# A change to a kernel

A Trainium2 kernel in Tile for eight cores. Each change is traced through the code before it is run; then its result is given, and at the end why.

## The inputs

From the reference program:

~~~python
D_MODEL = 2048
BATCH = 1
SEQ = 256
DEPTH = 1
GRID_W = 64
CTX_LEN = 256
MIX_W = D_MODEL
GDN_W = MIX_W // 2
HYENA_W = MIX_W - GDN_W
GDN_HEADS = 8
GDN_HEAD_DIM = GDN_W // GDN_HEADS
GDN_CONV = 5
GDN_CHUNK = 64
HYENA_CONV = 3
HYENA_EMB = 33
HYENA_FILTER_W = 64
HYENA_DECAY_TARGET = 1e-2
HYENA_FAST_PCT = 0.3
HYENA_SLOW_PCT = 1.5
D_FF = ((8 * D_MODEL // 3 + 255) // 256) * 256
EPS = 1e-6
COL_K = 0
COL_V = COL_K + GDN_W
COL_Q = COL_V + GDN_W
COL_BETA = COL_Q + GDN_W
COL_Z = COL_BETA + 4 * GDN_HEADS
COL_HY = COL_Z + GDN_W
IN_COLS = COL_HY + 3 * HYENA_W
kernel_name = "hybrid_gdn_hyena_prefix_dit_block"
~~~

The reference program's inputs, by name, type and shape, before any split over the cores:

~~~text
x: bfloat16 [1, 256, 2048]
c: bfloat16 [1, 2048]
ctx: bfloat16 [1, 256, 2048]
c_ctx: bfloat16 [2048]
w_mod: bfloat16 [1, 2048, 12288]
b_mod: bfloat16 [1, 12288]
norm_pre_mix: bfloat16 [1, 2048]
norm_post_mix: bfloat16 [1, 2048]
norm_pre_ffn: bfloat16 [1, 2048]
norm_post_ffn: bfloat16 [1, 2048]
w_in: bfloat16 [1, 2048, 7200]
conv_qkv: bfloat16 [1, 5, 3072]
a_log: bfloat16 [1, 2, 8]
dt_bias: bfloat16 [1, 2, 8]
gdn_norm: bfloat16 [1, 128]
conv_hy: bfloat16 [1, 3, 3072]
conv_hy_b: bfloat16 [1, 3072]
filt_w1: bfloat16 [1, 33, 64]
filt_b1: bfloat16 [1, 64]
filt_freq1: bfloat16 [1, 64]
filt_w2: bfloat16 [1, 64, 64]
filt_b2: bfloat16 [1, 64]
filt_freq2: bfloat16 [1, 64]
filt_w3: bfloat16 [1, 64, 64]
filt_b3: bfloat16 [1, 64]
filt_freq3: bfloat16 [1, 64]
filt_w4: bfloat16 [1, 64, 2048]
hyena_bias: bfloat16 [1, 1024]
w_out: bfloat16 [1, 2048, 2048]
w_gate: bfloat16 [1, 2048, 5632]
w_up: bfloat16 [1, 2048, 5632]
w_down: bfloat16 [1, 5632, 2048]
~~~

## The kernel

This version passes the check below. Parts that the changes do not touch are left out, as marked.

~~~python
import math
import numpy as np
import concourse.bass as bass
import concourse.tile as tile
from concourse import mybir
_ALL = ("core_a", "core_b", "hbm")
_GROUPS = [list(range(8))]
BF = mybir.dt.bfloat16
F32 = mybir.dt.float32
ACT = mybir.ActivationFunctionType
OP = mybir.AluOpType
AX = mybir.AxisListType
EPS = 1e-6
BIG = 1e30
def input_shard_spec():
    return {
        "w_gate": (None, None, _ALL),
        "w_up": (None, None, _ALL),
        "w_down": (None, _ALL, None),
        "w_out": (None, None, _ALL),
        "a_log": (None, None, _ALL),
        "dt_bias": (None, None, _ALL),
        "filt_b1": (None, None),
    }
def _consts():
# ... lines 26 to 28 left out
    same = (blk[:, None] == blk[None, :]).astype(np.float32)
    le = (i[:, None] <= i[None, :]).astype(np.float32)
    ge = (i[:, None] >= i[None, :]).astype(np.float32)
    half = np.zeros((2, 128, 128), np.float32)
# ... lines 33 to 41 left out
    ident = np.eye(128, dtype=np.float32)
    ka = np.concatenate(
        [ident, same * le, same * ge, same, half[0], half[1]] + tric + big_e + big_t + [idc] + lvl,
        axis=1).astype(ml_dtypes.bfloat16)
    t = np.arange(256)
    ang = 2 * np.pi / 512.0 * np.outer(t + 0.5, t + 0.5)
    cm = np.cos(ang).astype(np.float32).reshape(2, 128, 256).transpose(1, 0, 2).reshape(128, 512)
    sm = np.sin(ang).astype(np.float32).reshape(2, 128, 256).transpose(1, 0, 2).reshape(128, 512)
    kd = np.concatenate([cm, sm], axis=1).astype(ml_dtypes.bfloat16)
    L = 256
# ... lines 52 to 56 left out
    zt = np.ascontiguousarray(z.T)
# ... lines 58 to 60 left out
    win = np.exp(-t01[:, None] * deltas).astype(np.float32)
# ... lines 62 to 70 left out
    return ka, kd, cols, zt, win, np.eye(8, dtype=np.float32)
def kernel(tc, ins, outs):
    nc = tc.nc
    PE, V, A, G, SP = nc.tensor, nc.vector, nc.scalar, nc.gpsimd, nc.sync
    cka, ckd, ccols, czt, cdel, ceye8 = _consts()
    d_ka = nc.inline_tensor(cka, name="c_ka")
    d_kd = nc.inline_tensor(ckd, name="c_kd")
    d_co = nc.inline_tensor(ccols, name="c_co")
    d_zt = nc.inline_tensor(czt, name="c_zt")
# ... lines 80 to 82 left out
    pid = SP.partition_id()
    pid_a = A.partition_id()
    pid_g = G.partition_id()
    DEP = mybir.DependencyInfo(mybir.DependencyClass.Sync, mybir.DependencyReason.DATA)
    def after(inst, dep):
        tc.add_manual_dep(inst.ins, dep.ins.name, DEP, reason="pace")
    from contextlib import ExitStack
    st = ExitStack()
    with st:
        st.enter_context(tc.manual_schedule(engines={mybir.EngineType.PE}))
        cp = st.enter_context(tc.sbuf_pool(name="cp", bufs=1))
        wk = st.enter_context(tc.sbuf_pool(name="wk", bufs=2))
        pp = st.enter_context(tc.psum_pool(name="pp", bufs=8))
        def S(shape, dt=BF, name=None, tag=None, bufs=None):
            return cp.tile(shape, dt, name=name, tag=tag or name, bufs=bufs)
        def P(shape, dt=F32, name="ps"):
            return pp.tile(shape, dt, name=name, tag="ps", bufs=5)
        def P2(shape, dt=F32, name="ps2"):
            return pp.tile(shape, dt, name=name, tag="pj", bufs=3)
        def flat(ap):
            return ap.rearrange("p a b -> p (a b)")
        cc = S([128, 2, 16], name="cc")
        SP.dma_start(out=cc[:, 0, :], in_=ins["c"][0, :].rearrange("(p k) -> p k", k=16))
        SP.dma_start(out=cc[:, 1, :], in_=ins["c_ctx"][:].rearrange("(p k) -> p k", k=16))
        ka = S([128, cka.shape[1]], BF, name="ka")
        A.dma_start(out=ka[:, 0:128], in_=d_ka[:, 0:128])
        rows = S([16, 128], BF, name="rows")
        rowb = S([29, 128], BF, name="rowb")
        for t in range(2):
            A.dma_start(out=rows[6 * t:6 * t + 6, :],
                        in_=ins["b_mod"][0].rearrange("(s c) -> s c", s=6)[:, bass.ds(pid_a * 256 + 128 * t, 128)])
        A.dma_start(out=rows[12:14, :], in_=ins["norm_pre_mix"][0, bass.ds(pid_a * 256, 256)].rearrange("(a b) -> a b", a=2))
        A.dma_start(out=rows[14:16, :], in_=ins["norm_pre_ffn"][0, bass.ds(pid_a * 256, 256)].rearrange("(a b) -> a b", a=2))
        wmod = ins["w_mod"][0].rearrange("(p k) c -> p k c", k=16)
        big = []
        def bigload(out_, in_, depth=3):
            d = SP.dma_start(out=out_, in_=in_)
            if len(big) >= depth:
                after(d, big[-depth])
            big.append(d)
            return d
        wm = []
        def load_wm(j):
            w = S([128, 16, 256], name="wm%d" % j, tag="wm8", bufs=3)
            for k in range(2):
                bigload(w[:, 8 * k:8 * k + 8, :], wmod[:, 8 * k:8 * k + 8, bass.ds(pid * 256 + 2048 * j, 256)])
            wm.append(w)
        load_wm(0)
        load_wm(1)
        win = ins["w_in"][0].rearrange("(k p) c -> p k c", p=128)
        wb = S([128, 16, 32], name="wb")
        bigload(wb[:], win[:, :, 3072:3104])
        ct = S([128, 2, 2048], name="ct")
        xt = S([128, 2, 2048], name="xt")
        for m in range(2):
            bigload(ct[:, m, :], ins["ctx"][0, m * 128:(m + 1) * 128, :])
        bigload(ka[:, 128:], d_ka[:, 128:])
        ident = ka[:, 0:128]
        b_trif, b_trib, b_same = ka[:, 128:256], ka[:, 256:384], ka[:, 384:512]
        b_tric = ka[:, 768:896].rearrange("p (d c) -> p d c", d=2)
        big_e = ka[:, 896:1024].rearrange("p (d c) -> p d c", d=2)
        big_t = ka[:, 1024:1152].rearrange("p (d c) -> p d c", d=2)
        idc = ka[:, 1152:1216]
        lvl = ka[:, 1216:1600].rearrange("p (l c) -> p l c", l=6)
        for j in range(3):
            A.dma_start(out=rowb[5 * j:5 * j + 5, :], in_=ins["conv_qkv"][0, :, bass.ds(pid_a * 128 + 1024 * j, 128)])
        for j in range(3):
            A.dma_start(out=rowb[15 + 3 * j:18 + 3 * j, :], in_=ins["conv_hy"][0, :, bass.ds(pid_a * 128 + 1024 * j, 128)])
        A.dma_start(out=rowb[24:27, :], in_=ins["conv_hy_b"][0].rearrange("(j c) -> j c", j=3)[:, bass.ds(pid_a * 128, 128)])
        A.dma_start(out=rowb[27:28, :], in_=ins["hyena_bias"][0:1, bass.ds(pid_a * 128, 128)])
        A.dma_start(out=rowb[28:29, :], in_=ins["gdn_norm"][0:1, :])
        frt = S([6, 64], BF, name="frt")
        for j, nme in enumerate(("filt_b1", "filt_freq1", "filt_b2", "filt_freq2", "filt_b3", "filt_freq3")):
            G.dma_start(out=frt[j:j + 1, :], in_=ins[nme][0:1, :])
        zt = S([33, 256], F32, name="zt")
        fw1 = S([33, 64], BF, name="fw1")
        fw2 = S([64, 64], BF, name="fw2")
        fw3 = S([64, 64], BF, name="fw3")
        fw4 = S([64, 2, 128], BF, name="fw4")
        G.dma_start(out=zt[:], in_=d_zt[:, :])
        G.dma_start(out=fw1[:], in_=ins["filt_w1"][0])
        G.dma_start(out=fw2[:], in_=ins["filt_w2"][0])
        G.dma_start(out=fw3[:], in_=ins["filt_w3"][0])
        fw1f = S([33, 64], F32, name="fw1f")
        fw2f = S([64, 64], F32, name="fw2f")
        fw3f = S([64, 64], F32, name="fw3f")
        fw4f = S([64, 256], F32, name="fw4f")
        G.tensor_copy(fw1f[:], fw1[:])
        G.tensor_copy(fw2f[:], fw2[:])
        G.tensor_copy(fw3f[:], fw3[:])
        mhalf = S([128, 8], F32, name="mhalf")
        epst = S([128, 1], F32, name="epst")
        G.memset(mhalf[:], -0.5)
        G.memset(epst[:], EPS)
        G.dma_start(out=fw4[:], in_=ins["filt_w4"][0].rearrange("k (j c) -> k j c", j=2)[:, :, bass.ds(pid_g * 128, 128)])
        onehot = S([128, 8], F32, name="onehot")
        G.dma_start(out=onehot[:], in_=d_eye[bass.ds(pid_g, 1), :].partition_broadcast(128))
        gal = S([128, 2, 2], BF, name="gal")
        G.dma_start(out=gal[:, 0, :], in_=ins["a_log"][:, :, 0].partition_broadcast(128))
        G.dma_start(out=gal[:, 1, :], in_=ins["dt_bias"][:, :, 0].partition_broadcast(128))
        co = S([128, 6], F32, name="co")
        G.dma_start(out=co[:], in_=d_co[:, :])
        fwin = S([128, 2, 128], F32, name="fwin")
        G.dma_start(out=fwin[:], in_=d_del.rearrange("(m p) c -> p m c", p=128)[:, :, bass.ds(pid_g * 128, 128)])
        G.tensor_copy(fw4f[:], flat(fw4[:]))
        cosw, sinw, nsinw = [[co[:, 2 * j:2 * j + 1], co[:, 2 * j + 1:2 * j + 2]] for j in range(3)]
        csl = S([128, 16, 2], BF, name="csl")
        A.activation(csl[:].rearrange("p k v -> p v k"), cc[:], ACT.Silu)
        kf = S([128, 768], F32, name="kf")
        G.tensor_copy(kf[:, 0:640], ka[:, 128:768])
        trif, trib, same = kf[:, 0:128], kf[:, 128:256], kf[:, 256:384]
        half = [kf[:, 384:512], kf[:, 512:640]]
        fps = P([64, 6], BF, "fps")
        PE.transpose(fps[:], frt[:], ident[0:6, 0:6])
        fcol = S([64, 6], F32, name="fcol")
        V.tensor_copy(fcol[:], fps[:])
        fcur = [zt]
        lsins = []
        def flayer(li):
            w = (fw1f, fw2f, fw3f)[li]
            cur = fcur[-1]
            fp = P([64, 256], F32, "fp")
            PE.matmul(fp[:], w[:], cur[:], start=True, stop=True)
            arg = wk.tile([64, 256], F32, name="farg", bufs=1)
            V.tensor_scalar(arg[:], fp[:], fcol[:, 2 * li:2 * li + 1], fcol[:, 2 * li + 1:2 * li + 2], OP.add, OP.mult)
            V.tensor_scalar(arg[:], arg[:], 1.0 / (2 * math.pi), None, OP.mult)
            rnd = wk.tile([64, 256], F32, name="frnd", bufs=1)
            V.tensor_scalar(rnd[:], arg[:], 12582912.0, -12582912.0, OP.add, OP.add)
            V.tensor_tensor(arg[:], arg[:], rnd[:], OP.subtract)
            V.tensor_scalar(arg[:], arg[:], 0.4999999, -0.4999999, OP.min, OP.max)
            nxt = S([64, 256], F32, name="fh%d" % li)
            lsins.append(A.activation(nxt[:], arg[:], ACT.Sin, scale=2 * math.pi))
            fcur.append(nxt)
        flayer(0)
        rps = P([128, 16], BF, "rps")
        PE.transpose(rps[:], rows[:], ident[0:16, 0:16])
        rm = S([128, 16], F32, name="rm")
        V.tensor_copy(rm[:], rps[:])
        def rsqrt(dst, src, mul, add, n):
            V.tensor_scalar(dst, src, mul, add, OP.mult, OP.add)
            return G.tensor_tensor(dst, dst, mhalf[:, 0:n], OP.pow)
        mps = P([128, 4, 2], F32, "mps")
        for t in range(4):
            for k in range(16):
                PE.matmul(mps[:, t, :], wm[t // 2][:, k, (t % 2) * 128:(t % 2 + 1) * 128], csl[:, k, :], start=(k == 0), stop=(k == 15))
        flayer(1)
        modm = S([128, 2, 4], F32, name="modm")
        for t in range(2):
            V.tensor_scalar(modm[:, t, 2:4], mps[:, t, :], rm[:, 6 * t:6 * t + 1], None, OP.add)
            V.tensor_scalar(modm[:, t, 0:2], mps[:, 2 + t, :], rm[:, 6 * t + 1:6 * t + 2], 1.0, OP.add, OP.add)
            lastm = V.tensor_scalar(modm[:, t, 0:2], modm[:, t, 0:2], rm[:, 12 + t:13 + t], None, OP.mult)
        modall = S([128, 8, 8], F32, name="modall")
        def gather(dst, src):
            with tc.collective(replica_groups=_GROUPS, shared_outs=[dst], sems=1) as c_:
                (recv,) = c_.sems
                inc = c_.remote_dma_broadcast_einops(dst, src, remote_sem=recv, repeat="R p f -> S p R f")
                c_.wait_inc(recv, inc, acquire=[dst])
                return c_.last_trigger
        gather(modall[:], flat(modm[:]))
        flayer(2)
        rqs = P([128, 29], BF, "rqs")
        PE.transpose(rqs[:], rowb[:], ident[0:29, 0:29])
        rc = S([128, 29], F32, name="rc")
        V.tensor_copy(rc[:], rqs[:])
        win = ins["w_in"][0].rearrange("(k p) c -> p k c", p=128)
        for m in range(2):
            d = bigload(xt[:, m, :], ins["x"][0, m * 128:(m + 1) * 128, :])
            if m == 0:
                after(d, lastm)
        wcol = {}
        wq = S([128, 7, 16, 128], name="wq", tag="WQ")
        for nme, base in (("k", 0), ("v", 1024), ("q", 2048), ("vh", 4128 + 2048), ("x1", 4128 + 1024), ("x0", 4128), ("z", 3104)):
            w = wq[:, len(wcol)]
            bigload(w, win[:, :, bass.ds(pid * 128 + base, 128)])
            wcol[nme] = w
            if nme == "k":
                kd = S([128, ckd.shape[1]], BF, name="kd")
                A.dma_start(out=kd[:], in_=d_kd[:, :])
                cm = kd[:, 0:512].rearrange("p (a f) -> p a f", a=2)
                sm = kd[:, 512:1024].rearrange("p (a f) -> p a f", a=2)
        rbc = S([128, 4, 256], BF, name="rbc")
        G.dma_start(out=rbc[:, 0:2, :], in_=ins["b_mod"][0:1].rearrange("o (s c) -> o s c", s=6)[:, 2:6:3, bass.ds(pid_g * 256, 256)].partition_broadcast(128))
        G.dma_start(out=rbc[:, 2, :], in_=ins["norm_post_mix"][0:1, bass.ds(pid_g * 256, 256)].partition_broadcast(128))
        G.dma_start(out=rbc[:, 3, :], in_=ins["norm_post_ffn"][0:1, bass.ds(pid_g * 256, 256)].partition_broadcast(128))
        hT = S([128, 16, 512], name="hT")
        rr = S([128, 4], F32, name="rr")
        ssq = S([128, 4], F32, name="ssq")
        pows = []
        def layernorm(si, src):
            for m in range(2):
                i = 2 * si + m
                if m == 0:
                    junk = hT[:, 0:8, 256 * si:256 * si + 256]
                    A.activation(junk, src[:, m, :].rearrange("p (a b) -> p a b", b=256), ACT.Square, accum_out=ssq[:, i:i + 1])
                else:
                    junk = hT[:, 8:16, 256 * si:256 * si + 256]
                    sv = src[:, m, :].rearrange("p (a b) -> p a b", b=256)
                    V.scalar_tensor_tensor(junk, sv, 1.0, sv, OP.mult, OP.mult, accum_out=ssq[:, i:i + 1])
            i = 2 * si
            pows.append(rsqrt(rr[:, i:i + 2], ssq[:, i:i + 2], 1.0 / 2048, EPS, 2))
            dr = []
            for m in range(2):
                d_ = wk.tile([128, 128], BF, name="drr", bufs=4)
                V.tensor_scalar(d_[:], ident, rr[:, i + m:i + m + 1], None, OP.mult)
                dr.append(d_)
            vi = 1 - si
            for k2 in range(8):
                tp = P([128, 2, 256], F32, "tp")
                for kk_ in range(2):
                    k = 2 * k2 + kk_
                    for m in range(2):
                        PE.matmul(tp[:, kk_, m * 128:(m + 1) * 128], src[:, m, k * 128:(k + 1) * 128], dr[m][:], start=True, stop=True)
                for kk_ in range(2):
                    sl = slice(4 * kk_ + vi, 4 * kk_ + vi + 1)
                    sl2 = slice(4 * kk_ + 2 + vi, 4 * kk_ + 3 + vi)
                    dst = hT[:, 2 * k2 + kk_, 256 * si:256 * si + 256]
                    if kk_ == 0:
                        A.activation(dst, tp[:, kk_, :], ACT.Identity, scale=modall[:, k2, sl], bias=modall[:, k2, sl2])
                    else:
                        V.tensor_scalar(dst, tp[:, kk_, :], modall[:, k2, sl], modall[:, k2, sl2], OP.mult, OP.add)
                yield
        ones_b = S([128, 128], BF, name="ones_b")
# ... lines 305 to 326 left out
        G.memset(ATb[:], 0.0)
        def hs(h):
            return slice(64 * h, 64 * h + 64)
        idb = idc.unsqueeze(1).to_broadcast([128, 4, 64])
        def lvm(l):
            return lvl[:, l, :].unsqueeze(1).to_broadcast([128, 4, 64])
        def prod(L, Rr):
            o = P([128, 4, 64], F32, "np")
            for sy in range(4):
                for h in range(2):
                    PE.matmul(o[hs(h), sy, :], L[hs(h), sy, :], Rr[hs(h), sy, :], start=True, stop=True)
            return o
        res = {}
        def proj(nme, si, pad, key):
            pj = P2([128, 256], F32, "pj")
            for k in range(16):
                PE.matmul(pj[:], wcol[nme][:, k, :], hT[:, k, 256 * si:256 * si + 256], start=(k == 0), stop=(k == 15))
                if k in (3, 7, 11):
                    yield
            if pad is None:
                res[key] = pj
            else:
                pb = wk.tile([128, 256 + 2 * pad], BF, name="pb%d" % pad, bufs=3)
                G.memset(pb[:, 0:pad], 0.0)
                G.memset(pb[:, 256 + pad:256 + 2 * pad], 0.0)
                A.copy(pb[:, pad:pad + 256], pj[:])
                res[key] = pb
            yield
        def conv(pb, d0, n):
            cv = P2([128, 256], F32, "cv")
            for i in range(n):
                PE.matmul(cv[:], dg[:, d0 + i, :], pb[:, i:i + 256], start=(i == 0), stop=(i == n - 1))
            return cv
        def silu(dst, src):
            xc = wk.tile([128, 256], F32, name="sil_x")
            sg_ = wk.tile([128, 256], F32, name="sil_s")
            V.tensor_scalar(xc[:], src, -40.0, None, OP.max)
            A.activation(sg_[:], xc[:], ACT.Exp, scale=-1.0)
            A.activation(sg_[:], sg_[:], ACT.Ln, bias=1.0)
            A.activation(sg_[:], sg_[:], ACT.Exp, scale=-1.0)
            V.tensor_tensor(dst, xc[:], sg_[:], OP.mult)
        def unit(dst, raw, scale, bias):
            sq = wk.tile([128, 256], BF, name="un_q")
            V.tensor_tensor(sq[:], raw, raw, OP.mult)
            yield
            sp = P([128, 256], F32, "un_p")
            PE.matmul(sp[:], ones_b[:], sq[:], start=True, stop=True)
            rs = wk.tile([128, 256], F32, name="un_r")
            A.activation(rs[:], sp[:], ACT.Ln, scale=scale, bias=bias)
            A.activation(rs[:], rs[:], ACT.Exp, scale=-0.5)
            V.tensor_tensor(dst, raw, rs[:], OP.mult)
            yield
# ... lines 379 to 383 left out
        def stream(s):
# ... lines 385 to 416 left out
            kraw = wk.tile([128, 256], BF, name="kraw")
            silu(kraw[:], ck[:])
            dif = S([128, 2, 2, 64], F32, name="dif%d" % s)
            E = S([128, 2, 2, 64], BF, name="E%d" % s)
            V.tensor_tensor(dif[:], rp[:], g["gc"][:].unsqueeze(3).to_broadcast([128, 2, 2, 64]), OP.subtract)
            dm = wk.tile([128, 2, 2, 64], F32, name="dm", tag="un_r")
# ... lines 423 to 439 left out
            if s == 1:
                ET = g["ET"] = S([128, 2, 2, 64], BF, name="ET")
                dm = wk.tile([128, 2, 2, 64], F32, name="dm", tag="un_r")
# ... lines 443 to 448 left out
            vraw = wk.tile([128, 256], BF, name="vraw")
# ... lines 450 to 456 left out
            X = S([128, 4, 64], BF, name="X%d" % s)
            V.tensor_tensor(X[:].rearrange("p (d m) c -> p d m c", d=2), kk[:].unsqueeze(1).to_broadcast([128, 2, 2, 64]), E[:], OP.mult)
            T = wk.tile([128, 4, 64], BF, name="T%d" % s)
# ... lines 460 to 466 left out
            XT = S([128, 4, 64], BF, name="XT%d" % s)
            A.copy(XT[:], xp[:])
            TT = wk.tile([128, 4, 64], BF, name="TT%d" % s)
            V.tensor_tensor(TT[:], XT[:], lvm(0), OP.mult)
            V.tensor_tensor(TT[:], TT[:], idb, OP.add)
            XM = S([128, 4, 4, 64], BF, name="XM%d" % s)
# ... lines 473 to 476 left out
            for lv in range(1, 6):
                Z = wk.tile([128, 4, 64], BF, name="Z%d" % s)
# ... lines 479 to 496 left out
                if lv < 5:
                    o2 = prod(TT, Z)
                    Tn = wk.tile([128, 4, 64], BF, name="T%d" % s)
                    V.tensor_tensor(Tn[:], o2[:], T[:], OP.add)
                    o3 = prod(Z, TT)
                    TTn = wk.tile([128, 4, 64], BF, name="TT%d" % s)
                    V.tensor_tensor(TTn[:], o3[:], TT[:], OP.add)
                    TT, T = TTn, Tn
# ... lines 505 to 545 left out
            for n in range(4):
                for d in range(2):
# ... lines 548 to 551 left out
                    if n < steps:
                        ps = sps[h][:, n // 2, d, :]
                        Sn = wk.tile([128, 128], BF, name="Sn%d" % d, bufs=3)
# ... lines 555 to 563 left out
        def queries():
            yield from proj("q", 1, 2, "q")
            cq = conv(res["q"], 10, 5)
            qraw = wk.tile([128, 256], BF, name="kraw")
# ... lines 568 to 577 left out
            for m in range(2):
                for h in range(2):
                    c0 = m * 128 + h * 64
                    PE.matmul(kq[hs(h), m, :], kT[1][:, c0:c0 + 64], qTn[:, c0:c0 + 64], start=True, stop=True)
            for h in range(2):
                V.tensor_tensor(ATb[hs(h), :, 64 * h:64 * h + 64].rearrange("p (d m) c -> p d m c", d=2),
                                kq[hs(h)].unsqueeze(1).to_broadcast([64, 2, 2, 64]), gt[1]["ET"][hs(h)], OP.mult)
            tq = P([128, 2, 128], BF, "tq")
            for m in range(2):
                PE.transpose(tq[:, m, :], qTn[:, m * 128:(m + 1) * 128], ident)
            yield
            qd = S([128, 2, 2, 128], BF, name="qd")
# ... lines 590 to 594 left out
            for d in range(2):
                for m in range(2):
                    PE.transpose(tqd[:, d * 2 + m, :], qd[:, d, m, :], ident)
            qT = res["qT"] = S([128, 6, 128], BF, name="qT")
            A.copy(qT[:, 2:6, :], tqd[:])
            yield
        pm = S([128, 2, 2, 128], BF, name="pm")
        for m in range(2):
            fp = P([128, 2, 128], F32, "fp4")
            PE.matmul(flat(fp[:]), fcur[-1][:, m * 128:(m + 1) * 128], fw4f[:], start=True, stop=True)
            fb = wk.tile([128, 2, 128], F32, name="ffb", tag="farg", bufs=1)
            V.tensor_tensor(fb[:], fp[:], fwin[:, m, :].unsqueeze(1).to_broadcast([128, 2, 128]), OP.mult)
            if m == 0:
                V.memset(fb[0:1, 1, :], 0.0)
            G.tensor_tensor(pm[:, m, 0, :], fb[:, 0, :], fb[:, 1, :], OP.add)
            G.tensor_tensor(pm[:, m, 1, :], fb[:, 1, :], fb[:, 0, :], OP.subtract)
        Kr = S([128, 2, 128], F32, name="Kr")
        Ki = S([128, 2, 128], F32, name="Ki")
        for f in range(2):
            tC = P([128, 2, 128], F32, "tC")
            tS = P([128, 2, 128], F32, "tS")
            for m in range(2):
                PE.matmul(flat(tC[:]), cm[:, m, f * 128:(f + 1) * 128], flat(pm[:, m]), start=(m == 0), stop=(m == 1))
            for m in range(2):
                PE.matmul(flat(tS[:]), sm[:, m, f * 128:(f + 1) * 128], flat(pm[:, m]), start=(m == 0), stop=(m == 1))
            V.tensor_scalar(Kr[:, f, :], tC[:, 0, :], cosw[f], None, OP.mult)
            V.scalar_tensor_tensor(Kr[:, f, :], tS[:, 0, :], sinw[f], Kr[:, f, :], OP.mult, OP.add)
            V.tensor_scalar(Ki[:, f, :], tS[:, 1, :], cosw[f], None, OP.mult)
            V.scalar_tensor_tensor(Ki[:, f, :], tC[:, 1, :], nsinw[f], Ki[:, f, :], OP.mult, OP.add)
        def hyena():
            yield from proj("vh", 1, 1, "vh")
            yield from proj("x1", 1, 1, "x1")
            vcp = conv(res["vh"], 21, 3)
            x1c = conv(res["x1"], 18, 3)
            x1s = S([128, 256], F32, name="x1s", tag="fh2")
            A.activation(x1s[:], x1c[:], ACT.Identity, bias=rc[:, 25:26])
            uh = S([128, 256], BF, name="uh")
            V.scalar_tensor_tensor(uh[:], vcp[:], rc[:, 26:27], x1s[:], OP.add, OP.mult)
            yield
            yield from proj("x0", 1, 1, "x0")
            up = P([128, 2, 128], BF, "up")
            for m in range(2):
                PE.transpose(up[:, m, :], uh[:, m * 128:(m + 1) * 128], ident)
            ut = S([128, 2, 128], BF, name="ut")
            A.copy(ut[:], up[:])
            yield
            x0c = conv(res["x0"], 15, 3)
            x0s = S([128, 256], F32, name="x0s", tag="pm")
            A.activation(x0s[:], x0c[:], ACT.Identity, bias=rc[:, 24:25])
            yield
            uc = P2([128, 2, 128], F32, "uc")
            us = P2([128, 2, 128], F32, "us")
            for dst, mat in ((uc, cm), (us, sm)):
                for f in range(2):
                    for m in range(2):
                        PE.matmul(dst[:, f, :], mat[:, m, f * 128:(f + 1) * 128], ut[:, m, :], start=(m == 0), stop=(m == 1))
                yield
            t1 = S([128, 2, 128], F32, name="t1", tag="fh0")
            t2 = S([128, 2, 128], F32, name="t2", tag="fh1")
            Yr = S([128, 2, 128], BF, name="Yr")
            Yn = S([128, 2, 128], BF, name="Yn")
            V.tensor_tensor(t1[:], uc[:], Kr[:], OP.mult)
            V.tensor_tensor(t2[:], us[:], Ki[:], OP.mult)
            G.tensor_tensor(Yr[:], t1[:], t2[:], OP.add)
            t3 = S([128, 2, 128], F32, name="t3", tag="zt")
            t4 = S([128, 2, 128], F32, name="t4", tag="fw4f")
            V.tensor_tensor(t3[:], us[:], Kr[:], OP.mult)
            V.tensor_tensor(t4[:], uc[:], Ki[:], OP.mult)
            G.tensor_tensor(Yn[:], t3[:], t4[:], OP.subtract)
            yield
            yield from proj("z", 1, None, "z")
            zs = res["zs"] = S([128, 256], BF, name="zs")
            silu(zs[:], res["z"][:])
            yp = P2([128, 256], F32, "yp")
            for f in range(2):
                PE.matmul(yp[:], Yr[:, f, :], cm[:, f, :], start=(f == 0), stop=False)
            for f in range(2):
                PE.matmul(yp[:], Yn[:, f, :], sm[:, f, :], start=False, stop=(f == 1))
            yt = S([128, 256], F32, name="yt", tag="wbm")
            V.scalar_tensor_tensor(yt[:], uh[:], rc[:, 27:28], yp[:], OP.mult, OP.add)
            ym = S([128, 256], BF, name="ym")
            V.tensor_tensor(ym[:], yt[:], x0s[:], OP.mult)
            yall = res["yall"] = S([128, 8, 256], BF, name="yall")
            gather(yall[:], ym[:])
            yield
        def run(gen, n=1):
            for _ in range(n):
                try:
                    next(gen)
                except StopIteration:
                    return False
            return True
# ... lines 687 to 698 left out
        C, X_, Q, H = stream(0), stream(1), queries(), hyena()
# ... lines 700 to 712 left out
        for k in range(2):
            bigload(w5[:, 8 * k:8 * k + 8, :], wmod[:, 8 * k:8 * k + 8, bass.ds(pid * 256 + 2048 * 5, 256)])
        wm.append(w5)
        wout = S([128, 16, 256], name="wout", tag="ct")
        wosrc = ins["w_out"][0].rearrange("(k p) c -> p k c", p=128)
        for k in (1, 0):
            bigload(wout[:, 8 * k:8 * k + 8, :], wosrc[:, 8 * k:8 * k + 8, :])
        xres = S([128, 2, 256], name="xres")
        bigload(xres[:], ins["x"][0].rearrange("(m p) c -> p m c", p=128)[:, :, bass.ds(pid * 256, 256)])
        wg = S([128, 16, 640], name="wg")
        wu = S([128, 16, 768], name="wu", tag="WQ")
        gsrc = ins["w_gate"][0].rearrange("(k p) c -> p k c", p=128)
        usrc = ins["w_up"][0].rearrange("(k p) c -> p k c", p=128)
        for k4 in range(4):
            ks = slice(4 * k4, 4 * k4 + 4)
            bigload(wg[:, ks, :], gsrc[:, ks, 64:704])
        bigload(wu[:, :, 0:64], gsrc[:, :, 0:64])
        for k4 in range(4):
            ks = slice(4 * k4, 4 * k4 + 4)
            bigload(wu[:, ks, 64:768], usrc[:, ks, :])
        wdh = S([128, 4, 2048], name="wdh", tag="hT")
        dsrc = ins["w_down"][0]
        wd = [wdh[:, j] for j in range(4)]
        for j in range(4):
            bigload(wd[j], dsrc[64 + 128 * j:192 + 128 * j, :])
        wdx = S([128, 2, 2048], name="wdx", tag="wm8", bufs=3)
        wd += [wdx[:, 0], wdx[:, 1]]
        bigload(wd[4], dsrc[64 + 512:192 + 512, :])
        bigload(wd[5][0:64], dsrc[0:64, :])
        oss = S([128, 2], F32, name="oss")
        orr = S([128, 2], F32, name="orr")
        for m in range(2):
            oj = wk.tile([128, 128], BF, name="oj")
            A.activation(oj[:], pos[:, m, :], ACT.Square, accum_out=oss[:, m:m + 1])
        rsqrt(orr[:], oss[:], 1.0 / 128, EPS, 2)
        op_ = P([128, 256], BF, "op_")
        for m in range(2):
            on = wk.tile([128, 128], BF, name="on")
            V.tensor_scalar(on[:], pos[:, m, :], orr[:, m:m + 1], None, OP.mult)
            PE.transpose(op_[:, m * 128:(m + 1) * 128], on[:], ident)
        om = S([128, 256], BF, name="om")
        V.scalar_tensor_tensor(om[:], op_[:], rc[:, 28:29], zs[:], OP.mult, OP.mult)
        oall = S([128, 8, 256], BF, name="oall", tag="dg")
        gather(oall[:], om[:])
        grow = S([128, 2, 256], F32, name="grow", tag="nG1")
        def gmod(i):
            gp = P2([128, 256], F32, "gp")
            for k in range(16):
                PE.matmul(gp[:], csl[:, k, 0:1].to_broadcast([128, 128]), wm[2 + 3 * i][:, k, :], start=(k == 0), stop=(k == 15))
            V.tensor_tensor(grow[:, i, :], gp[:], rbc[:, i, :], OP.add)
            G.tensor_tensor(grow[:, i, :], grow[:, i, :], rbc[:, 2 + i, :], OP.mult)
        gmod(0)
        fps2 = P2([128, 4], F32, "fps2")
# ... lines 766 to 775 left out
        for m in range(2):
            j0 = wk.tile([128, 256], F32, name="j1", tag="sil_x")
# ... lines 778 to 784 left out
        for m in range(2):
            pw = pws[0][:, m, :]
            j1 = wk.tile([128, 256], F32, name="j1", tag="sil_x")
            A.activation(j1[:], pw, ACT.Square, accum_out=st3[:, m, 0:1])
            V.tensor_tensor(u[:, m, :], pw, grow[:, 0, :], OP.mult)
            j2 = wk.tile([128, 256], F32, name="frnd", bufs=1)
            V.scalar_tensor_tensor(j2[:], u[:, m, :], 1.0, xres[:, m, :], OP.mult, OP.mult, accum_out=st3[:, m, 1:2])
            j3 = wk.tile([128, 256], F32, name="j1", tag="sil_x")
# ... lines 793 to 799 left out
        r2 = S([128, 2], F32, name="r2")
        rsqrt(r1[:], sums[:, :, 0], 1.0 / 2048, EPS, 2)
        q1 = S([128, 2], F32, name="q1")
        V.tensor_tensor(q1[:], r1[:], sums[:, :, 2], OP.mult)
        V.scalar_tensor_tensor(q1[:], sums[:, :, 1], 2.0, q1[:], OP.mult, OP.add)
        V.tensor_tensor(q1[:], q1[:], r1[:], OP.mult)
        V.tensor_tensor(q1[:], q1[:], sums[:, :, 3], OP.add)
        rsqrt(r2[:], q1[:], 1.0 / 2048, EPS, 2)
        sres = S([128, 2, 256], F32, name="sres", tag="XM1")
        hpre = S([128, 2, 256], BF, name="hpre", tag="KB0")
# ... lines 810 to 813 left out
        for t in range(2):
            for m in range(2):
                PE.transpose(hp[:, t, m * 128:(m + 1) * 128], hpre[:, m, t * 128:(t + 1) * 128], ident)
        h2 = S([128, 2, 256], BF, name="h2", tag="KB1")
        for t in range(2):
            V.tensor_scalar(h2[:, t, :], hp[:, t, :], fmod[:, 2 * t + 1:2 * t + 2], fmod[:, 2 * t:2 * t + 1], OP.mult, OP.add)
        h2all = S([128, 8, 512], BF, name="h2all", tag="wm8", bufs=3)
        gather(h2all[:], h2[:].rearrange("p a b -> p (a b)"))
        ff = S([128, 6, 256], BF, name="ff", tag="kf")
        for j in range(6):
            pg = P2([128, 2, 256], F32, "pg")
            for i in range(2 if j < 5 else 1):
                for k in range(16):
                    if j == 5:
                        w = wu[:, k, 0:128]
                    elif i == 0:
                        w = wg[:, k, 128 * j:128 * j + 128]
                    else:
                        w = wu[:, k, 128 + 128 * j:256 + 128 * j]
                    PE.matmul(pg[:, i, :], w, h2all[:, k // 2, (k % 2) * 256:(k % 2) * 256 + 256], start=(k == 0), stop=(k == 15))
            sg = wk.tile([128, 256], BF, name="sg")
            if j < 5:
                A.activation(sg[:], pg[:, 0, :], ACT.Silu)
                V.tensor_tensor(ff[:, j, :], pg[:, 1, :], sg[:], OP.mult)
            else:
                A.activation(sg[0:64, :], pg[0:64, 0, :], ACT.Silu)
                V.tensor_tensor(ff[0:64, j, :], pg[64:128, 0, :], sg[0:64, :], OP.mult)
# ... lines 841 to 847 left out
        om_ = S([128, 2, 256], BF, name="outm", tag="UW0")
        oa = S([128, 2, 8, 256], BF, name="oa", tag="wm8", bufs=3)
        def down(m, nb):
            pdp = P2([128, 512], F32, "pdp")
            for j in range(6):
                M = 128 if j < 5 else 64
                PE.matmul(pdp[:], ff[0:M, j, m * 128:(m + 1) * 128], wd[j][0:M, nb * 512:(nb + 1) * 512], start=(j == 0), stop=(j == 5))
            dst = flat(pdA[:, m, 2 * nb:2 * nb + 2, :])
            if nb % 2 == 0:
                A.copy(dst, pdp[:])
            else:
                V.tensor_copy(dst, pdp[:])
        def exchange(m):
            rd = rdA[m]
            with tc.collective(replica_groups=_GROUPS, shared_outs=[rd[:]], sems=1) as c_:
                (recv,) = c_.sems
                inc = c_.remote_dma_broadcast_einops(rd[:], pdA[:, m], remote_sem=recv, rearrange="R p S f -> S p R f")
                c_.wait_inc(recv, inc, acquire=[rd[:]])
        def total(m):
            ps_ = P([128, 256], F32, "fs")
            for r in range(8):
                PE.matmul(ps_[:], ident, rdA[m][:, r, :], start=(r == 0), stop=(r == 7))
            j4 = wk.tile([128, 256], F32, name="j1", tag="sil_x")
            A.activation(j4[:], ps_[:], ACT.Square, accum_out=fst[:, m:m + 1])
            V.tensor_tensor(vf[:, m, :], ps_[:], grow[:, 1, :], OP.mult)
            gather(fall[:, m, :].unsqueeze(2), fst[:, m:m + 1])
        def finish(m):
            V.tensor_reduce(fsum[:, m:m + 1], fall[:, m, :], AX.X, OP.add)
            rsqrt(r3[:, m:m + 1], fsum[:, m:m + 1], 1.0 / 2048, EPS, 1)
            V.scalar_tensor_tensor(om_[:, m, :], vf[:, m, :], r3[:, m:m + 1], sres[:, m, :], OP.mult, OP.add)
            gather(oa[:, m], om_[:, m, :])
            (SP, A)[m].dma_start(out=out[0, m * 128:(m + 1) * 128, :].rearrange("p (r c) -> p r c", r=8), in_=oa[:, m])
# ... lines 880 to 892 left out
~~~

## The check

Each version is built for the chip and then run in the instruction-level simulator with its race detector on. The run must end, and the outputs must be finite and agree with the reference within bounds. A version can fail by a data race, a semaphore race, a deadlock, NaN or inf, wrong values, a read of memory that it has not written, or a refusal by the build. The simulator fills memory that was never written with NaN and refuses most reads of bytes that still belong to an earlier tile. Tile gives a tile its slot at its first write; tiles of one tag take their slots in the order in which the code first writes them, while other ready work may be reordered; a deadlock over slots is found when the kernel is built.

## Change 1, to the kernel above

~~~diff
--- before.py
+++ after.py
@@ -106,6 +106,12 @@
         SP.dma_start(out=cc[:, 1, :], in_=ins["c_ctx"][:].rearrange("(p k) -> p k", k=16))
         ka = S([128, cka.shape[1]], BF, name="ka")
         A.dma_start(out=ka[:, 0:128], in_=d_ka[:, 0:128])
+        zt = S([33, 256], F32, name="zt")
+        fw1 = S([33, 64], BF, name="fw1")
+        fw2 = S([64, 64], BF, name="fw2")
+        fw3 = S([64, 64], BF, name="fw3")
+        A.dma_start(out=zt[:], in_=d_zt[:, :])
+        A.dma_start(out=fw1[:], in_=ins["filt_w1"][0])
         rows = S([16, 128], BF, name="rows")
         rowb = S([29, 128], BF, name="rowb")
         for t in range(2):
@@ -136,7 +142,6 @@
         xt = S([128, 2, 2048], name="xt")
         for m in range(2):
             bigload(ct[:, m, :], ins["ctx"][0, m * 128:(m + 1) * 128, :])
-        bigload(ka[:, 128:], d_ka[:, 128:])
         ident = ka[:, 0:128]
         b_trif, b_trib, b_same = ka[:, 128:256], ka[:, 256:384], ka[:, 384:512]
         b_tric = ka[:, 768:896].rearrange("p (d c) -> p d c", d=2)
@@ -154,22 +159,16 @@
         frt = S([6, 64], BF, name="frt")
         for j, nme in enumerate(("filt_b1", "filt_freq1", "filt_b2", "filt_freq2", "filt_b3", "filt_freq3")):
             G.dma_start(out=frt[j:j + 1, :], in_=ins[nme][0:1, :])
-        zt = S([33, 256], F32, name="zt")
-        fw1 = S([33, 64], BF, name="fw1")
-        fw2 = S([64, 64], BF, name="fw2")
-        fw3 = S([64, 64], BF, name="fw3")
         fw4 = S([64, 2, 128], BF, name="fw4")
-        G.dma_start(out=zt[:], in_=d_zt[:, :])
-        G.dma_start(out=fw1[:], in_=ins["filt_w1"][0])
         G.dma_start(out=fw2[:], in_=ins["filt_w2"][0])
         G.dma_start(out=fw3[:], in_=ins["filt_w3"][0])
         fw1f = S([33, 64], F32, name="fw1f")
         fw2f = S([64, 64], F32, name="fw2f")
         fw3f = S([64, 64], F32, name="fw3f")
         fw4f = S([64, 256], F32, name="fw4f")
-        G.tensor_copy(fw1f[:], fw1[:])
-        G.tensor_copy(fw2f[:], fw2[:])
-        G.tensor_copy(fw3f[:], fw3[:])
+        V.tensor_copy(fw1f[:], fw1[:])
+        V.tensor_copy(fw2f[:], fw2[:])
+        V.tensor_copy(fw3f[:], fw3[:])
         mhalf = S([128, 8], F32, name="mhalf")
         epst = S([128, 1], F32, name="epst")
         G.memset(mhalf[:], -0.5)
@@ -188,10 +187,6 @@
         cosw, sinw, nsinw = [[co[:, 2 * j:2 * j + 1], co[:, 2 * j + 1:2 * j + 2]] for j in range(3)]
         csl = S([128, 16, 2], BF, name="csl")
         A.activation(csl[:].rearrange("p k v -> p v k"), cc[:], ACT.Silu)
-        kf = S([128, 768], F32, name="kf")
-        G.tensor_copy(kf[:, 0:640], ka[:, 128:768])
-        trif, trib, same = kf[:, 0:128], kf[:, 128:256], kf[:, 256:384]
-        half = [kf[:, 384:512], kf[:, 512:640]]
         fps = P([64, 6], BF, "fps")
         PE.transpose(fps[:], frt[:], ident[0:6, 0:6])
         fcol = S([64, 6], F32, name="fcol")
@@ -214,6 +209,7 @@
             lsins.append(A.activation(nxt[:], arg[:], ACT.Sin, scale=2 * math.pi))
             fcur.append(nxt)
         flayer(0)
+        flayer(1)
         rps = P([128, 16], BF, "rps")
         PE.transpose(rps[:], rows[:], ident[0:16, 0:16])
         rm = S([128, 16], F32, name="rm")
@@ -221,11 +217,11 @@
         def rsqrt(dst, src, mul, add, n):
             V.tensor_scalar(dst, src, mul, add, OP.mult, OP.add)
             return G.tensor_tensor(dst, dst, mhalf[:, 0:n], OP.pow)
+        flayer(2)
         mps = P([128, 4, 2], F32, "mps")
         for t in range(4):
             for k in range(16):
                 PE.matmul(mps[:, t, :], wm[t // 2][:, k, (t % 2) * 128:(t % 2 + 1) * 128], csl[:, k, :], start=(k == 0), stop=(k == 15))
-        flayer(1)
         modm = S([128, 2, 4], F32, name="modm")
         for t in range(2):
             V.tensor_scalar(modm[:, t, 2:4], mps[:, t, :], rm[:, 6 * t:6 * t + 1], None, OP.add)
@@ -238,8 +234,7 @@
                 inc = c_.remote_dma_broadcast_einops(dst, src, remote_sem=recv, repeat="R p f -> S p R f")
                 c_.wait_inc(recv, inc, acquire=[dst])
                 return c_.last_trigger
-        gather(modall[:], flat(modm[:]))
-        flayer(2)
+        tr_mod = gather(modall[:], flat(modm[:]))
         rqs = P([128, 29], BF, "rqs")
         PE.transpose(rqs[:], rowb[:], ident[0:29, 0:29])
         rc = S([128, 29], F32, name="rc")
@@ -248,42 +243,45 @@
         for m in range(2):
             d = bigload(xt[:, m, :], ins["x"][0, m * 128:(m + 1) * 128, :])
             if m == 0:
-                after(d, lastm)
+                after(d, tr_mod)
+        bigload(ka[:, 128:], d_ka[:, 128:])
+        kf = S([128, 768], F32, name="kf")
+        G.tensor_copy(kf[:, 0:640], ka[:, 128:768])
+        trif, trib, same = kf[:, 0:128], kf[:, 128:256], kf[:, 256:384]
+        half = [kf[:, 384:512], kf[:, 512:640]]
         wcol = {}
-        wq = S([128, 7, 16, 128], name="wq", tag="WQ")
         for nme, base in (("k", 0), ("v", 1024), ("q", 2048), ("vh", 4128 + 2048), ("x1", 4128 + 1024), ("x0", 4128), ("z", 3104)):
-            w = wq[:, len(wcol)]
-            bigload(w, win[:, :, bass.ds(pid * 128 + base, 128)])
+            w = S([128, 16, 128], name="w_" + nme, tag="W%d" % len(wcol))
+            bigload(w[:], win[:, :, bass.ds(pid * 128 + base, 128)])
             wcol[nme] = w
-            if nme == "k":
+            if nme == "q":
                 kd = S([128, ckd.shape[1]], BF, name="kd")
-                A.dma_start(out=kd[:], in_=d_kd[:, :])
+                bigload(kd[:], d_kd[:, :])
                 cm = kd[:, 0:512].rearrange("p (a f) -> p a f", a=2)
                 sm = kd[:, 512:1024].rearrange("p (a f) -> p a f", a=2)
         rbc = S([128, 4, 256], BF, name="rbc")
-        G.dma_start(out=rbc[:, 0:2, :], in_=ins["b_mod"][0:1].rearrange("o (s c) -> o s c", s=6)[:, 2:6:3, bass.ds(pid_g * 256, 256)].partition_broadcast(128))
-        G.dma_start(out=rbc[:, 2, :], in_=ins["norm_post_mix"][0:1, bass.ds(pid_g * 256, 256)].partition_broadcast(128))
-        G.dma_start(out=rbc[:, 3, :], in_=ins["norm_post_ffn"][0:1, bass.ds(pid_g * 256, 256)].partition_broadcast(128))
+        SP.dma_start(out=rbc[:, 0:2, :], in_=ins["b_mod"][0:1].rearrange("o (s c) -> o s c", s=6)[:, 2:6:3, bass.ds(pid * 256, 256)].partition_broadcast(128))
+        SP.dma_start(out=rbc[:, 2, :], in_=ins["norm_post_mix"][0:1, bass.ds(pid * 256, 256)].partition_broadcast(128))
+        SP.dma_start(out=rbc[:, 3, :], in_=ins["norm_post_ffn"][0:1, bass.ds(pid * 256, 256)].partition_broadcast(128))
         hT = S([128, 16, 512], name="hT")
         rr = S([128, 4], F32, name="rr")
-        ssq = S([128, 4], F32, name="ssq")
+        ssq = S([128, 2, 4], F32, name="ssq")
         pows = []
         def layernorm(si, src):
             for m in range(2):
                 i = 2 * si + m
-                if m == 0:
-                    junk = hT[:, 0:8, 256 * si:256 * si + 256]
-                    A.activation(junk, src[:, m, :].rearrange("p (a b) -> p a b", b=256), ACT.Square, accum_out=ssq[:, i:i + 1])
-                else:
-                    junk = hT[:, 8:16, 256 * si:256 * si + 256]
-                    sv = src[:, m, :].rearrange("p (a b) -> p a b", b=256)
-                    V.scalar_tensor_tensor(junk, sv, 1.0, sv, OP.mult, OP.mult, accum_out=ssq[:, i:i + 1])
+                sv = src[:, m, :].rearrange("p (a b) -> p a b", b=256)
+                A.activation(hT[:, 8 * m:8 * m + 4, 256 * si:256 * si + 256], sv[:, 0:4], ACT.Square, accum_out=ssq[:, 0, i:i + 1])
+                V.scalar_tensor_tensor(hT[:, 8 * m + 4:8 * m + 8, 256 * si:256 * si + 256], sv[:, 4:8], 1.0, sv[:, 4:8], OP.mult, OP.mult, accum_out=ssq[:, 1, i:i + 1])
             i = 2 * si
-            pows.append(rsqrt(rr[:, i:i + 2], ssq[:, i:i + 2], 1.0 / 2048, EPS, 2))
+            with tc.high_priority():
+                V.tensor_tensor(ssq[:, 0, i:i + 2], ssq[:, 0, i:i + 2], ssq[:, 1, i:i + 2], OP.add)
+                pows.append(rsqrt(rr[:, i:i + 2], ssq[:, 0, i:i + 2], 1.0 / 2048, EPS, 2))
             dr = []
             for m in range(2):
                 d_ = wk.tile([128, 128], BF, name="drr", bufs=4)
-                V.tensor_scalar(d_[:], ident, rr[:, i + m:i + m + 1], None, OP.mult)
+                with tc.high_priority():
+                    V.tensor_scalar(d_[:], ident, rr[:, i + m:i + m + 1], None, OP.mult)
                 dr.append(d_)
             vi = 1 - si
             for k2 in range(8):
@@ -598,29 +596,32 @@
             qT = res["qT"] = S([128, 6, 128], BF, name="qT")
             A.copy(qT[:, 2:6, :], tqd[:])
             yield
-        pm = S([128, 2, 2, 128], BF, name="pm")
-        for m in range(2):
-            fp = P([128, 2, 128], F32, "fp4")
-            PE.matmul(flat(fp[:]), fcur[-1][:, m * 128:(m + 1) * 128], fw4f[:], start=True, stop=True)
-            fb = wk.tile([128, 2, 128], F32, name="ffb", tag="farg", bufs=1)
-            V.tensor_tensor(fb[:], fp[:], fwin[:, m, :].unsqueeze(1).to_broadcast([128, 2, 128]), OP.mult)
-            if m == 0:
-                V.memset(fb[0:1, 1, :], 0.0)
-            G.tensor_tensor(pm[:, m, 0, :], fb[:, 0, :], fb[:, 1, :], OP.add)
-            G.tensor_tensor(pm[:, m, 1, :], fb[:, 1, :], fb[:, 0, :], OP.subtract)
         Kr = S([128, 2, 128], F32, name="Kr")
         Ki = S([128, 2, 128], F32, name="Ki")
-        for f in range(2):
-            tC = P([128, 2, 128], F32, "tC")
-            tS = P([128, 2, 128], F32, "tS")
-            for m in range(2):
-                PE.matmul(flat(tC[:]), cm[:, m, f * 128:(f + 1) * 128], flat(pm[:, m]), start=(m == 0), stop=(m == 1))
-            for m in range(2):
-                PE.matmul(flat(tS[:]), sm[:, m, f * 128:(f + 1) * 128], flat(pm[:, m]), start=(m == 0), stop=(m == 1))
-            V.tensor_scalar(Kr[:, f, :], tC[:, 0, :], cosw[f], None, OP.mult)
-            V.scalar_tensor_tensor(Kr[:, f, :], tS[:, 0, :], sinw[f], Kr[:, f, :], OP.mult, OP.add)
-            V.tensor_scalar(Ki[:, f, :], tS[:, 1, :], cosw[f], None, OP.mult)
-            V.scalar_tensor_tensor(Ki[:, f, :], tC[:, 1, :], nsinw[f], Ki[:, f, :], OP.mult, OP.add)
+        def taps():
+            pm = S([128, 2, 2, 128], BF, name="pm")
+            for m in range(2):
+                fp = P([128, 2, 128], F32, "fp4")
+                PE.matmul(flat(fp[:]), fcur[-1][:, m * 128:(m + 1) * 128], fw4f[:], start=True, stop=True)
+                fb = wk.tile([128, 2, 128], F32, name="ffb", tag="farg", bufs=1)
+                V.tensor_tensor(fb[:], fp[:], fwin[:, m, :].unsqueeze(1).to_broadcast([128, 2, 128]), OP.mult)
+                if m == 0:
+                    V.memset(fb[0:1, 1, :], 0.0)
+                G.tensor_tensor(pm[:, m, 0, :], fb[:, 0, :], fb[:, 1, :], OP.add)
+                G.tensor_tensor(pm[:, m, 1, :], fb[:, 1, :], fb[:, 0, :], OP.subtract)
+            yield
+            for f in range(2):
+                tC = P([128, 2, 128], F32, "tC")
+                tS = P([128, 2, 128], F32, "tS")
+                for m in range(2):
+                    PE.matmul(flat(tC[:]), cm[:, m, f * 128:(f + 1) * 128], flat(pm[:, m]), start=(m == 0), stop=(m == 1))
+                for m in range(2):
+                    PE.matmul(flat(tS[:]), sm[:, m, f * 128:(f + 1) * 128], flat(pm[:, m]), start=(m == 0), stop=(m == 1))
+                V.tensor_scalar(Kr[:, f, :], tC[:, 0, :], cosw[f], None, OP.mult)
+                V.scalar_tensor_tensor(Kr[:, f, :], tS[:, 0, :], sinw[f], Kr[:, f, :], OP.mult, OP.add)
+                V.tensor_scalar(Ki[:, f, :], tS[:, 1, :], cosw[f], None, OP.mult)
+                V.scalar_tensor_tensor(Ki[:, f, :], tC[:, 1, :], nsinw[f], Ki[:, f, :], OP.mult, OP.add)
+                yield
         def hyena():
             yield from proj("vh", 1, 1, "vh")
             yield from proj("x1", 1, 1, "x1")
@@ -632,6 +633,7 @@
             V.scalar_tensor_tensor(uh[:], vcp[:], rc[:, 26:27], x1s[:], OP.add, OP.mult)
             yield
             yield from proj("x0", 1, 1, "x0")
+            yield from taps()
             up = P([128, 2, 128], BF, "up")
             for m in range(2):
                 PE.transpose(up[:, m, :], uh[:, m * 128:(m + 1) * 128], ident)
@@ -639,7 +641,7 @@
             A.copy(ut[:], up[:])
             yield
             x0c = conv(res["x0"], 15, 3)
-            x0s = S([128, 256], F32, name="x0s", tag="pm")
+            x0s = S([128, 256], F32, name="x0s")
             A.activation(x0s[:], x0c[:], ACT.Identity, bias=rc[:, 24:25])
             yield
             uc = P2([128, 2, 128], F32, "uc")
@@ -720,25 +722,18 @@
         xres = S([128, 2, 256], name="xres")
         bigload(xres[:], ins["x"][0].rearrange("(m p) c -> p m c", p=128)[:, :, bass.ds(pid * 256, 256)])
         wg = S([128, 16, 640], name="wg")
-        wu = S([128, 16, 768], name="wu", tag="WQ")
+        wus = [S([128, 3, 640], name="wu%d" % i, tag="W%d" % i) for i in range(6)]
+        wgu = S([128, 16, 128], name="wgu", tag="W6")
         gsrc = ins["w_gate"][0].rearrange("(k p) c -> p k c", p=128)
         usrc = ins["w_up"][0].rearrange("(k p) c -> p k c", p=128)
         for k4 in range(4):
             ks = slice(4 * k4, 4 * k4 + 4)
             bigload(wg[:, ks, :], gsrc[:, ks, 64:704])
-        bigload(wu[:, :, 0:64], gsrc[:, :, 0:64])
-        for k4 in range(4):
-            ks = slice(4 * k4, 4 * k4 + 4)
-            bigload(wu[:, ks, 64:768], usrc[:, ks, :])
-        wdh = S([128, 4, 2048], name="wdh", tag="hT")
-        dsrc = ins["w_down"][0]
-        wd = [wdh[:, j] for j in range(4)]
-        for j in range(4):
-            bigload(wd[j], dsrc[64 + 128 * j:192 + 128 * j, :])
-        wdx = S([128, 2, 2048], name="wdx", tag="wm8", bufs=3)
-        wd += [wdx[:, 0], wdx[:, 1]]
-        bigload(wd[4], dsrc[64 + 512:192 + 512, :])
-        bigload(wd[5][0:64], dsrc[0:64, :])
+        for i in range(6):
+            n = 3 if i < 5 else 1
+            bigload(wus[i][:, 0:n, :], usrc[:, 3 * i:3 * i + n, 64:704])
+        bigload(wgu[:, :, 0:64], gsrc[:, :, 0:64])
+        bigload(wgu[:, :, 64:128], usrc[:, :, 0:64])
         oss = S([128, 2], F32, name="oss")
         orr = S([128, 2], F32, name="orr")
         for m in range(2):
@@ -818,18 +813,29 @@
         for t in range(2):
             V.tensor_scalar(h2[:, t, :], hp[:, t, :], fmod[:, 2 * t + 1:2 * t + 2], fmod[:, 2 * t:2 * t + 1], OP.mult, OP.add)
         h2all = S([128, 8, 512], BF, name="h2all", tag="wm8", bufs=3)
-        gather(h2all[:], h2[:].rearrange("p a b -> p (a b)"))
+        tr_h2 = gather(h2all[:], flat(h2[:]))
+        wdh = S([128, 4, 2048], name="wdh", tag="hT")
+        dsrc = ins["w_down"][0]
+        wd = [wdh[:, j] for j in range(4)]
+        for j in range(4):
+            d = bigload(wd[j], dsrc[64 + 128 * j:192 + 128 * j, :])
+            if j == 0:
+                after(d, tr_h2)
+        wdx = S([128, 2, 2048], name="wdx", tag="wm8", bufs=3)
+        wd += [wdx[:, 0], wdx[:, 1]]
+        bigload(wd[4], dsrc[64 + 512:192 + 512, :])
+        bigload(wd[5][0:64], dsrc[0:64, :])
         ff = S([128, 6, 256], BF, name="ff", tag="kf")
         for j in range(6):
             pg = P2([128, 2, 256], F32, "pg")
             for i in range(2 if j < 5 else 1):
                 for k in range(16):
                     if j == 5:
-                        w = wu[:, k, 0:128]
+                        w = wgu[:, k, :]
                     elif i == 0:
                         w = wg[:, k, 128 * j:128 * j + 128]
                     else:
-                        w = wu[:, k, 128 + 128 * j:256 + 128 * j]
+                        w = wus[k // 3][:, k % 3, 128 * j:128 * j + 128]
                     PE.matmul(pg[:, i, :], w, h2all[:, k // 2, (k % 2) * 256:(k % 2) * 256 + 256], start=(k == 0), stop=(k == 15))
             sg = wk.tile([128, 256], BF, name="sg")
             if j < 5:
~~~

### Trace

1. Hunks in order.
 - `zt` and `fw1` loads move from the G queue to A. `fw2` and `fw3` stay on G, and the three float copies go to V.
 - `ka[:, 128:]` and `kf` move to after the `xt` loads.
 - `flayer(1)` and `flayer(2)` move ahead of `mps`.
 - `after(d, lastm)` becomes `after(d, tr_mod)`.
 - `wq` (tag `WQ`) becomes seven tiles, tags `W0`..`W6`. The `kd` load moves to SP, after "q". The `rbc` loads move to SP.
 - `ssq` grows to [128,2,4], and each layernorm block is split between A and V.
 - The filter block becomes the generator `taps()`, run inside `hyena()` after proj "x0". `x0s` loses tag `pm`.
 - `wu` becomes `wus[0..5]` and `wgu`. The `w_down` loads move behind `tr_h2`.

2. Loads changed to A and SP. Is a cast hidden there? The Trainium skill's DMA page lets only the gpsimd path cast. `b_mod` and the `norm_pre_*` rows already go to BF tiles on A, so `rbc` from `b_mod` needs no cast. `norm_post_*` and `filt_w1` are raw inputs loaded to BF tiles, with `fw1f` made by a separate copy. `czt` is made in a partly left out `_consts`. Nothing printed shows a cast. `rbc` on SP uses `pid`, which is SP's own register.

3. `ka[:, 128:]`. Who reads it before its new load? The printed steps in between use `ident` only: `ident[0:6, 0:6]`, `ident[0:16, 0:16]`, `ident[0:29, 0:29]`. The views `b_trif` and `lvl` are only names. `kf` is copied after the load in code, so Tile has a write to order the read against. This closes.

4. Filter layers. `fcur` starts as `[zt]`. Layer 0 writes `fh0`, layer 1 `fh1`, layer 2 `fh2`. PE order is fps, fp0, fp1, rps, fp2, mps. Each `fp` is freed by a V op, and `farg` and `frnd` (bufs=1) are consumed on V and A before the next layer. PE waits for Sin on A, and no Sin waits for a later PE instruction. `fw2f` and `fw3f` are written earlier in code. This closes.

5. `tr_mod`. `gather` already returned `c_.last_trigger`. `xt[0]` then waits for a trigger that depends on `modm`, thus on `wm0` and `wm1`, which precede it on SP. No cycle is visible.

6. Weights. A `W` tile is 16*128*2 = 4096 bytes, and seven make 28672, the size of the old `wq`. `wus[i]` is 3*640*2 = 3840 and fits. D_FF is 5632, so each core has 704 columns; `64:704` is 640 wide. k=0 reads `wus[0][:,0]`, k=8 reads `wus[2][:,2]`, and k=15 reads `wus[5][:,0]`, the one row loaded with n=1. Old `wu` column 128+128j was up column 64+128j, the same as now. `wgu` holds gate 0:64 and up 0:64, as j=5 expects. This closes.

7. Layernorm. For m=0, A squares blocks 0..3 and V blocks 4..7, with junk in `hT` rows 0..3 and 4..7. For m=1 the junk rows are 8..11 and 12..15. Both sums are written before `ssq[:, 0, i:i+2]` is added to `ssq[:, 1, i:i+2]`. The total is the same over 2048 columns. This closes.

8. `wm8` and `hT`. After the change `h2all` is first written before `wdx`, then `oa`, with three slots. `wdh` waits for `hT`, whose readers are the projections. The first `w_down` load waits for the h2 trigger, and that trigger needs no `w_down`. This closes.

9. `taps()` and the tags the filter tiles share. `taps` reads `fcur[-1]`, which is `fh2`, in `PE.matmul(flat(fp[:]), fcur[-1][:, m * 128:(m + 1) * 128], fw4f[:], ...)`. Which other tiles use those tags? `x1s = S([128, 256], F32, name="x1s", tag="fh2")`, `t1` (`fh0`), `t2` (`fh1`), `t3` (`zt`), `t4` (`fw4f`). `t1` to `t4` are written after `taps`. `x1s` is written before it: `A.activation(x1s[:], x1c[:], ...)` precedes `proj("x0")`, and `yield from taps()` follows that. Before the change the matmuls on `fh2` stood ahead of `hyena`.

10. What does this do to the slot? Pool `cp` has bufs=1, so tag `fh2` has one slot. `x1s` may take it only when all accessors of `fh2` are done, and the last is the second `fp4` matmul in `taps`. So the A write of `x1s` waits for a PE instruction later in code. PE is under `manual_schedule`, so PE runs in code order.

11. Is there already a cycle in `hyena` alone? Before `fp4`, PE must pass proj "vh", proj "x1", both convs and proj "x0". `uh` needs `x1s`, but its transposes come after `taps`. Tag `pj` has three slots. `vcp` and `x1c` stay live, since `x1c` is freed by `x1s` and `vcp` by `uh`. Proj "x0" takes the third slot, and its `A.copy` frees it if A runs that copy ahead of the blocked `x1s`. Alone, `hyena` may get through on one spare slot.

12. With the other generators. Proj "x0" yields after k=3, 7 and 11, and `hyena` yields before it too. `queries` runs `proj("q", ...)` and `conv` through `P2`, and the same tag serves other `P2` tiles. If another `pj` is part-filled when proj "x0" starts, the tag needs vcp, x1c, that `pj` and x0's `pj`: four slots of three. PE would stop at x0's first matmul. The other `pj` finishes only with later PE work, and vcp and x1c only after `fp4`, also later. That is a closed cycle. The same holds with the roles exchanged. The driver that sets the interleave is left out, so this cannot be traced to a certainty.

13. Does `ps` add pressure? `tC` and `tS` are live together, two of five slots, and streams may hold `ps` tiles over yields. The stream bodies are partly left out. `taps` also adds three yields to `hyena`; the printed `run` stops cleanly at StopIteration, but whether the driver drains `H` is not printed.

14. `x0s` with its own tag adds 1024 bytes; growth is small. The values of `Kr` and `Ki` are written in `taps` before `t1` reads them.

15. Weighing. Indices, weights, layernorm and loads close. The one inverted lifetime is `x1s` on the single slot of `fh2`, needed by a matmul that the fixed PE order puts later, while two of the three `pj` slots stay held. A scheduler that reorders A could escape it if the driver keeps the generators apart on `pj`. The forecast is a slot deadlock found at the build, with a pass still possible.

Verdict before the run: it deadlocks (chance of passing: 40 in 100).

### Result

The version passed the check.

## Why change 1 passed

A near version read memory that it had not written, or went out of bounds:

~~~text
concourse.bass_interp.WorkerFailure: Worker process crashed during simulation: 1 (exit code 1), 2 (exit code 1), 3 (exit code 1), 4 (exit code 1), 5 (exit code 1), 7 (exit code 1), 8 (exit code 1)
Worker 1 raised RuntimeError: Attempt to read data for sbuf tensor ka_114 (id: 7) accessed memory that's uninitialized
(The other workers' errors are in this exception's `raised`, and on stderr.)
~~~

From that version to this one:

~~~diff
--- before.py
+++ after.py
@@ -188,8 +188,4 @@
         csl = S([128, 16, 2], BF, name="csl")
         A.activation(csl[:].rearrange("p k v -> p v k"), cc[:], ACT.Silu)
-        kf = S([128, 768], F32, name="kf")
-        G.tensor_copy(kf[:, 0:640], ka[:, 128:768])
-        trif, trib, same = kf[:, 0:128], kf[:, 128:256], kf[:, 256:384]
-        half = [kf[:, 384:512], kf[:, 512:640]]
         fps = P([64, 6], BF, "fps")
         PE.transpose(fps[:], frt[:], ident[0:6, 0:6])
@@ -250,4 +246,8 @@
                 after(d, tr_mod)
         bigload(ka[:, 128:], d_ka[:, 128:])
+        kf = S([128, 768], F32, name="kf")
+        G.tensor_copy(kf[:, 0:640], ka[:, 128:768])
+        trif, trib, same = kf[:, 0:128], kf[:, 128:256], kf[:, 256:384]
+        half = [kf[:, 384:512], kf[:, 512:640]]
         wcol = {}
         for nme, base in (("k", 0), ("v", 1024), ("q", 2048), ("vh", 4128 + 2048), ("x1", 4128 + 1024), ("x0", 4128), ("z", 3104)):
~~~

The easiest place to break was the moved constant load. `bigload(ka[:, 128:], d_ka[:, 128:])` now comes after the `xt` loads, and Tile draws a read-after-write edge only from a write that the code has already traced. A read placed ahead of it would wait for nothing on those columns.

The line that keeps it right is `G.tensor_copy(kf[:, 0:640], ka[:, 128:768])`, which moved with the load and stands directly after it. The printed reads before the load use `ident`, which is `ka[:, 0:128]`, loaded at the start by A; the views such as `b_trif` and `lvl` are names, not reads.

In the near version the copy stayed behind `csl`, before the load. The message names `ka_114` as read while uninitialized, and the copy of columns 128 to 767 is the only access of `ka` that differs between the two versions, so it is the read meant.

The slot risk on tag `fh2` did not close into a cycle: the build accepted `x1s` ahead of the `fp4` matmuls. The likely reason is that `x1s` runs on A, which the manual schedule does not fix, and that the three `pj` slots sufficed.

On a chip. No chip run of this version is shown, and a pass in the simulator leaves that open.

The trace in hindsight. Step 15 and the verdict went wrong. The cycle of step 12 holds only if another generator's part-filled `pj` stands beside `vcp`, `x1c` and x0's `pj`, "four slots of three"; no printed line places one there, and step 15 made that supposition the forecast. Step 11 had already found, from printed lines, that `hyena` alone may get through on the third slot: the `A.copy` that frees x0's `pj` does not depend on `x1s`. A conjecture about an unseen interleave should have stayed below that.

Step 9 was right that `taps` now reads `fh2` after `x1s` is written in code. Step 10 was right that PE keeps code order and that the write of `x1s` on A waits for the second `fp4` matmul; that wait alone is no cycle.

Step 3 named the correct protection for `ka` and closed the place that the near version broke.

To carry over. When a load is moved later in a Tile kernel, check that every read of those bytes moves behind it in code, since a read traced first gets no wait on the load. Rank a slot cycle that needs an unprinted interleave below what the printed lines close.
